# A change to a kernel

A Trainium2 kernel in raw Bass. Each change is traced through the code before it is run; then its result is given, and at the end why.

## The inputs

From the reference program:

~~~python
D_MODEL = 2048
BATCH = 1
SEQ = 256
DEPTH = 2
PLE_DIM = 256
N_EVEN = (DEPTH + 1) // 2
N_ODD = DEPTH // 2
CHUNK = 64
CONV_W = 4
EPS = 1e-6
A_DK = 128
A_WIDTH = D_MODEL // 2
A_HEADS = A_WIDTH // A_DK
A_DV = A_WIDTH // A_HEADS
A_QK = A_HEADS * A_DK
B_WIDTH = D_MODEL // 2
B_BLOCK = 128
B_BLOCKS = B_WIDTH // B_BLOCK
LRU_C = 8.0
C_DK = 128
C_DV = 256
C_WIDTH = D_MODEL
C_HEADS = C_WIDTH // C_DV
C_QK = C_HEADS * C_DK
EVEN_IN = 2 * A_QK + 2 * A_WIDTH + 2 * B_WIDTH
EVEN_MIX = A_WIDTH + B_WIDTH
ODD_IN = 2 * C_QK + 3 * C_WIDTH + 2 * C_HEADS
ODD_MIX = C_WIDTH
N_EVEN_2 = (DEPTH + 1) // 2
N_ODD_2 = DEPTH // 2
N_MEM = 256
ROPE_THETA = 500000.0
ROT_FRAC = 4
Q_BLOCK = 128
MLA_HEADS = 8
MLA_Q_RANK = 512
MLA_KV_RANK = 256
MLA_NOPE = 128
MLA_ROPE = 64
MLA_V = 128
MOBA_HEADS = 8
MOBA_DH = 128
MOBA_BLOCK = 256
MOBA_TOPK = 3
MOBA_QCHUNK = 32
SWA_HEADS = 16
SWA_KV_HEADS = 2
SWA_DH = 64
SWA_WINDOW = 128
DIL_HEADS = 6
DIL_DH = 128
MEM_HEADS = 4
MEM_DH = 128
def setup_inputs(seed=0):
    out = dict(first_inputs(seed))
    for name, value in second_inputs(seed + 1).items():
        if name != "x":
            out[name + "_2"] = value
    return out
def setup_inputs(seed=0):
    import zlib
    import numpy as np
    out = dict(_drawn_inputs(seed))
    spreads = {}
    factors = {'e_norm': 4.604,
     'a_lb_logits': 8.0,
     'a_norm': 7.356,
     'b_conv_b': 3.951,
     'b_b_r': 8.0,
     'b_b_i': 8.0,
     'o_norm': 5.548,
     'c_conv_b': 8.0,
     'c_b_i': 8.0,
     'c_norm': 8.0,
     'ple_norm': 4.487,
     'ev_norm_g_2': 8.0,
     'ev_q_norm_g_2': 8.0,
     'ev_kv_norm_g_2': 8.0,
     'ev_mem_norm_g_2': 8.0,
     'od_norm_g_2': 8.0,
     'od_sinks_2': 48.776,
     'od_mem_norm_g_2': 8.0,
     'final_norm_g_2': 7.852}
    for name, (base, spread) in spreads.items():
        noise = np.random.default_rng([zlib.crc32(name.encode()), seed]).standard_normal(out[name].shape)
        drawn = base * np.exp(spread * noise) if base else spread * noise
        out[name] = __import__('jax').numpy.asarray(drawn.astype(out[name].dtype))
    for name, factor in factors.items():
        out[name] = (out[name] * factor).astype(out[name].dtype)
    return out
~~~

## The kernel

This version passes the check below. Parts that the changes do not touch are left out, as marked.

~~~python
import numpy as np
T = 256
P = 128
D = 2048
KD = D // P
EPS = 1e-6
SLOTS = 4
RAW_SLOTS = 8
CELLS_MAX = 4
PACKED = P // 2
NEG = -1.0e30
def stage_table():
# ... lines 13 to 52 left out
def unit_cells(blocks, nb):
    n = 2 if blocks < 16 else 8 if blocks == 16 else 10
    small, more = divmod(blocks, n)
    out, k = [], 0
    for q in range(n):
        m = small + (q < more)
# ... lines 59 to 131 left out
def build(nc, A, out):
# ... lines 133 to 138 left out
    ADD, SUB, MUL, MAX = ALU.add, ALU.subtract, ALU.mult, ALU.max
# ... lines 140 to 142 left out
    with ctx:
# ... lines 144 to 165 left out
        rs = sb("rs", [P, 5, T])
        RS_LAYER, RS_PLE, RS_Q, RS_MEM, RS_FIRST = range(5)
# ... lines 168 to 172 left out
        small = sb("small", [P, 64])
# ... lines 174 to 181 left out
        ps = ctx.enter_context(nc.psum_tensor("ps", [P, 8, 512], F32))
# ... lines 183 to 211 left out
        sq_ready, sq_added, sums_ready = sem("sq_ready"), sem("sq_added"), sem("sums_ready")
        sq_folded = sem("sq_folded")
        var_ready, std_ready = sem("var_ready"), sem("std_ready")
# ... lines 215 to 254 left out
        for name, squares, additions in (("x", 8, 7), ("ple0", 8, 7), ("h1", 8, 7), ("mem", 8, 7), ("ple1", 8, 7),
                                         ("first", 16, 14), ("cq", 2, 1), ("ckv", 1, 0), ("x3", 8, 7), ("last", 8, 6)):
# ... lines 257 to 275 left out
        ROOTS = {"x": 0, "ple0": 1, "h1": 2, "mem": 3, "ple1": 4, "first": 5, "x2": 6, "cq": 7, "ckv": 8, "x3": 9,
                 "last": 10}
# ... lines 278 to 331 left out
        def wait_lo(eng, st, p, q, back=0):
# ... lines 333 to 338 left out
            last = st.pairs - 1
# ... lines 340 to 342 left out
            count = LO_COUNT[st.unit0 + last * st.upp + q]
            eng.wait_ge(lo_dve if mine else lo_pool, (p + before) * each + (count - last * each))
# ... lines 345 to 438 left out
        def _(pe):
# ... lines 440 to 508 left out
            def sums(name):
                acc, half = square_sums(name)
                if ROOTS[name] and not half:
                    pe.wait_ge(var_ready, ROOTS[name])
                pe.wait_ge(sq_folded, ROOTS[name] + 1)
                mm(ps[:, 7, half * T:half * T + T], ones[:, :], acc[:, 0, :], start=True, stop=True).then_inc(sums_ready, 1)
# ... lines 515 to 522 left out
            def turn_scale(n, *which):
                pe.wait_ge(rs_ready, n)
                for i, scale in enumerate(which):
                    for t in range(2):
                        at = T + 2 * i + t
                        ins = mm(ps[:, 7, at:at + 1], rs[:, scale, t * P:(t + 1) * P], ident[:, 0:1],
# ... lines 529 to 544 left out
            turn_scale(1, RS_LAYER)
# ... lines 546 to 620 left out
            turn_scale(2, RS_LAYER)
# ... lines 622 to 679 left out
            turn_scale(3, RS_LAYER, RS_MEM)
# ... lines 681 to 725 left out
            def attend(couples, gate, a, values_ready, memory_ready=None):
                def chunk(c):
                    p, first, last = gate_chunk(couples, c)
                    product(ST[gate], p, p % 2, units=range(first, last - int(c == len(couples) - 1)))
                scores(couples[0], memory_ready)
                chunk(0)
                for c, heads in enumerate(couples):
# ... lines 733 to 735 left out
                    else:
                        p, _, last = gate_chunk(couples, c)
                        product(ST[gate], p, p % 2, units=range(last - 1, last))
# ... lines 739 to 758 left out
            turn_scale(5, RS_LAYER)
# ... lines 760 to 767 left out
            pe.wait_ge(var_ready, ROOTS["last"])
            pe.wait_ge(sq_added, NORMS["last"][3])
            for b in range(2):
                mm(ps[:, 7, 0:T], ones[:, :], sq_sum[:, b, :], start=(b == 0), stop=False)
            for b in range(2):
                pe.wait_ge(sq_ready, NORMS["last"][2] + b)
                ins = mm(ps[:, 7, 0:T], ones[:, :], sq_own[:, b, :], start=False, stop=(b == 1))
            ins.then_inc(sums_ready, 1)
        @block.scalar
        def _(act):
# ... lines 778 to 809 left out
            def square(name, j, src, gain=None):
# ... lines 811 to 815 left out
                elif name == "last" and static and j == 7:
                    dst = sq_own
                elif static and j == 0:
                    dst = square_sums(name)[0]
                    if name != "x2":
                        act.wait_ge(var_ready, ROOTS[name])
# ... lines 822 to 830 left out
                else:
                    for b in range(2):
                        ins = af(dst[:, b, :], src[:, b, :], ACT.Square, scale=gain[:, b:b + 1])
# ... lines 834 to 836 left out
            def round_h(name, update, j, par, gain):
# ... lines 838 to 847 left out
                else:
                    for b in range(2):
                        ins = af(x[:, ds(j * 2 + b, 1), 0:T], hp[:, b:b + 1, :], ACT.Copy,
                                 scale=cols[:, ds(j * 2 + (COL_AT[gain] + b), 1)])
# ... lines 852 to 854 left out
            def gain_stream(name, j, par, src, gain):
                if not (isinstance(j, int) and j < 2):
                    act.wait_ge(x_ready, j + (XR[name] - 1))
                for b in range(2):
                    ins = af(spare(5 - par)[:, b, :], src[:, b, :], ACT.Copy,
                             scale=cols[:, ds(j * 2 + (COL_AT[gain] + b), 1)])
# ... lines 861 to 863 left out
            def root(name, which):
                act.wait_ge(var_ready, ROOTS[name] + 1)
                af(rs[:, which, :], ps[:, 6, 0:T], ACT.Abs_reciprocal_sqrt).then_inc(std_ready, 1)
# ... lines 867 to 881 left out
            af(small[:, 57:58], ones[:, 0:1], ACT.Copy)
# ... lines 883 to 886 left out
            def lru_sigmoids(n):
# ... lines 888 to 891 left out
                af(ob[:, 8 + n, :], pre[:, 0:T], ACT.Sigmoid, bias=col("b_b_r", 1, n)).then_inc(lr_act, 1)
                af(pre[:, T:2 * T], pre[:, T:2 * T], ACT.Sigmoid, bias=col("b_b_i", 1, n)).then_inc(lr_act, 1)
            def ein_behind(p, par, q):
                if (p, q) == (2, 2):
                    root("x", RS_LAYER)
                if (p, q) == (3, 1):
                    act.wait_ge(par_in, 1)
                    af(small[:, 0:24], small[:, 0:24], ACT.Exp).then_inc(par_exp, 1)
# ... lines 900 to 902 left out
                if p == 9:
# ... lines 904 to 908 left out
                    af(ps[:, 4 + q // 2, q % 2 * T:(q % 2 + 1) * T], r, ACT.Tanh,
                       scale=small[:, 40 + q:41 + q]).then_inc(lr_th, 1)
                    act.wait_ge(lr_th, q + 1)
                    af(r, r, ACT.Exp, scale=small[:, 48 + q:49 + q]).then_inc(lr_a, 1)
# ... lines 913 to 930 left out
            def hgrn_inputs(p, par, q):
                if p == 0 and 1 <= q <= 4:
# ... lines 933 to 935 left out
                    af(spare(4 + c), w[:, 8 + 2 * c:10 + 2 * c, :], ACT.Sigmoid, scale=-1.0).then_inc(hg_sig, 1)
# ... lines 937 to 941 left out
                if 0 <= hd < 8:
                    act.wait_ge(hg_sig, 9 + hd // 2)
                    af(w[:, 8 + hd, :], spare(4 + hd // 2)[:, hd % 2, :], ACT.Ln, bias=small[:, 24 + hd:25 + hd],
                       scale=small[:, 32 + hd:33 + hd]).then_inc(hg_logf, 1)
# ... lines 946 to 955 left out
            def head_roots(c):
                r = w[:, 8 + 2 * c:10 + 2 * c, :]
                act.wait_ge(hn_sums, c + 1)
                step(af(r, spare(HN_BANK[c]), ACT.Abs_reciprocal_sqrt, bias=small[:, 56:57], scale=1.0 / P))
# ... lines 960 to 1043 left out
            def tail(l, norm, gain):
# ... lines 1045 to 1057 left out
                def gate_norm(p, par, q):
                    if isinstance(p, int) and p == 0:
                        if q == 3:
                            round_h(None, so.name, 7, 1, None)
                        if q == 5:
                            root(ple.name, RS_PLE)
# ... lines 1064 to 1092 left out
            def oqk_behind(p, par, q):
                if isinstance(p, int):
                    end_of_gate(p, q, ST["gate0"], "h1", "o_norm")
                    if p == 1 and q == 4:
                        root("h1", RS_LAYER)
# ... lines 1098 to 1104 left out
            def mg_behind(p, par, q):
                if p == 0 and q == 4:
                    conv_sigmoid(7, 1)
                if p == 0 and q == 10:
                    act.wait_ge(mg_in, 1)
                    af(w[:, 36, :], w[:, 36, :], ACT.Exp, scale=-1.0).then_inc(mg_exp, 1)
# ... lines 1111 to 1122 left out
                if p == 1 and q == 13:
                    act.wait_ge(mg_g, 2)
                    af(small[:, 0:16], ps[:, 7, 0:16], ACT.Copy).then_inc(mg_gcols, 1)
# ... lines 1126 to 1128 left out
            stage("ogz", count=4, peel=4, behind=lambda p, par, q: root("mem", RS_MEM) if (p, q) == (2, 6) else None)
# ... lines 1130 to 1143 left out
            for hd in range(8):
                gates_chunk(3 * hd)
                act.wait_ge(ml_mask, hd + 1)
                for kt in range(2):
                    af(sm[:, 0, kt, kt * P:T], sm[:, 0, kt, kt * P:T], ACT.Exp, scale=-1.0,
                       bias=small[:, 8 * kt + hd:8 * kt + hd + 1]).then_inc(ml_e, 1)
                act.wait_ge(ml_s, hd + 1)
                af(ps[:, 5, T:2 * T], ps[:, 5, T:2 * T], ACT.Exp, scale=-2.0).then_inc(ml_e, 1)
# ... lines 1152 to 1157 left out
                af(w[:, 41, :], ps[:, 7, 0:T], ACT.Square, scale=float(np.sqrt(EPS))).then_inc(ml_e, 1)
# ... lines 1159 to 1163 left out
                af(w[:, 41, :], ps[:, 5, 0:T], ACT.Abs_reciprocal_sqrt).then_inc(ml_std, 1)
# ... lines 1165 to 1178 left out
            def evc_behind(p, par, q):
                end_of_gate(p, q, ST["gate1"], "first", "ev_norm")
                if (p, q) == (1, 4):
                    root("first", RS_FIRST)
                if (p, q) == (1, 6):
                    root("x2", RS_LAYER)
                if (p, q) in MEMORY_AT:
                    memory_stream(MEMORY_AT.index((p, q)))
            def rank_gain(name, j, bank, after):
                act.wait_ge(x_ready, after)
                act.wait_ge(pair_out, STORED["evc"] + j + 1)
                for b in range(2):
                    gain = col("ev_q_norm", 1, 2 * j + b) if name == "cq" else col("ev_kv_norm", 1, b)
                    ins = af(spare(bank)[:, b, :], w[:, 29 + 2 * j + b, :], ACT.Copy, scale=gain)
# ... lines 1193 to 1204 left out
            def rank_roots(p, par, q):
                if q == 4:
                    square("ckv", 0, w[:, 33:35, :])
                if q == 11:
                    root("cq", RS_Q)
                if q == 14:
                    root("ckv", RS_KV)
# ... lines 1212 to 1218 left out
            def exps(heads, a, which=(0, 1)):
                for i in which:
                    hd = heads[i]
                    act.wait_ge(at_neg, a + i + 1)
                    s4 = small[:, 16 * i:16 * i + 16]
                    for qt in range(2):
                        probs = ps[:, 4 + i, qt * T:qt * T + keys(hd, qt)]
                        ins = af(probs, probs, ACT.Exp, bias=s4[:, qt:qt + 1],
# ... lines 1227 to 1229 left out
                    if hd["sink"] is not None:
                        ins = af(s4[:, 4:6], s4[:, 0:2], ACT.Exp, bias=col("sinks", 1, hd["sink"]))
# ... lines 1232 to 1241 left out
            def attend(couples, gate, a, then):
                st = ST[gate]
                def chunk(c, start, end):
                    p, first, last = gate_chunk(couples, c)
                    for q in range(first, last)[start:end]:
                        rounded(st, p, q)
                def sigmoid(p):
                    act.wait_ge(pair_out, st.pair0 + p + 1)
                    af(gs[:, (st.pair0 + p) % 2, :, :], ps[:, banks(st, p), 0:T], ACT.Sigmoid).then_inc(g_sig, 1)
                chunk(0, 0, 4)
                exps(couples[0], a, (0,))
                chunk(0, 4, 5)
                exps(couples[0], a, (1,))
                chunk(0, 5, 8)
                for c, heads in enumerate(couples):
                    p, _, last = gate_chunk(couples, c)
                    for start, end in ((0, 2), (2, 4)):
                        if c + 1 < len(couples):
                            chunk(c + 1, start, end)
                        else:
                            for q in range(start, end):
                                rounded(ST[then], 0, q)
                        if start == 0:
                            turned_copy(heads, a + 2 * c)
                    if last == st.upp and heads[0]["sink"] is None:
                        sigmoid(p)
                    if c + 1 < len(couples):
                        for i in range(2):
                            chunk(c + 1, 4 + i, 5 + i)
                            exps(couples[c + 1], a + 2 * c + 2, (i,))
                        if last == st.upp and heads[0]["sink"] is not None:
                            sigmoid(p)
                        chunk(c + 1, 6, 8)
            attend(MLA_COUPLES, "evgate_a", 0, "evmoba")
            stage("evmoba", done=4)
            stage("evmobav", peel=2)
            stage("evmemq", peel=2)
            attend(MOBA_COUPLES, "evgate_b", 8, "evout")
            def evout_behind(p, par, q):
                if q == 5 and not (isinstance(p, int) and p == 0):
                    round_h("x3", "evout", p - 1, par + 1, "od_norm")
                if start_of(p, q, 8):
                    act.wait_ge(at_done, 20)
                    act.dma_start(rope[:], A["rope_od"]).then_inc(rope_loaded, 32)
                    for j in range(2):
                        stream("mem3", j, j)
            def memory3(j, par):
                if isinstance(j, int) and j < 2:
                    act.wait_ge(stream_loaded[par], 16 * ((STREAM["mem3"] + j) // 2 + 1))
                else:
                    act.wait_ge(stream_loaded[par], (j - par) * 8 + 16 * ((STREAM["mem3"] + par) // 2 + 1))
                gain_stream("mem3", j, par, sm[:, par, :, :], "od_mem_norm")
            def x3_norm(p, par, q):
                if isinstance(p, int) and p == 0 and q == 5:
                    round_h("x3", "evout", 7, 1, "od_norm")
                if isinstance(p, int) and p == 1 and q == 3:
                    root("x3", RS_LAYER)
                if q == 7:
                    if isinstance(p, int) and p == 1:
                        act.wait_ge(sq_added, NORMS["x3"][3])
                    memory3(p, par)
                    act.wait_ge(gained, p + (GAIN["mem3"] + 1))
                    stream("mem3", p + 2, par)
            def last_norm(p, par, q):
                if q == 5 and not (isinstance(p, int) and p == 0):
                    square_last(p - 1)
                    gain_last(p - 1)
            def square_last(j):
                act.wait_ge(pair_out, j + (ST["odout"].pair0 + 1))
                square("last", j, h[:, ds(j * 2, 2), :])
            def gain_last(j):
                act.wait_ge(sq_ready, j + (NORMS["last"][0] + 1))
                for b in range(2):
                    ins = af(h[:, ds(j * 2 + b, 1), :], h[:, ds(j * 2 + b, 1), :], ACT.Copy,
                             scale=cols[:, ds(j * 2 + (COL_AT["final_norm_2"] + b), 1)])
                    if b == 0:
                        step.post(ins)
                ins.then_inc(h_gained, 1)
            stage("evout", done=4, behind=evout_behind, peel=3)
            stage("odin", count=6, peel=2, behind=x3_norm)
            stage("odin", first=6, count=8, peel=2, behind=lambda p, par, q: memory3(p, par) if q == 7 else None)
            stage("odin", first=8, peel=2)
            stage("odkey")
            stage("odv")
            stage("odw")
            stage("odmemq", peel=2)
            stage("odmem", peel=2)
# ... lines 1329 to 1338 stand in the diff
                if b == 0:
                    step.post(ins)
            ins.then_inc(h_gained, 1)
        @block.vector
        def _(dve):
            step = Steps(dve, dve_step)
            tt, ts, stt, cp = (nc.vector.tensor_tensor, nc.vector.tensor_scalar, nc.vector.scalar_tensor_tensor,
                               nc.vector.tensor_copy)
            def split(src, gain, x, kt, count):
                if gain is not None:
                    step(tt(tb[:, :, :], src, wide(gain, 2), MUL))
                    src = tb[:, :, :]
                hi = x[:, ds(kt, 2), 0:T]
                step(cp(hi, src))
                tt(x[:, ds(kt, 2), T:2 * T], src, hi.bitcast(F32), SUB).then_inc(x_ready, 1)
                dve.wait_ge(x_ready, count)
            def lower(st, p, par):
                if isinstance(p, int) and p < st.lo_from:
                    return
                assert isinstance(p, int) or loop_first[0] >= st.lo_from or not st.lo_dve
                for q in st.lo_dve:
                    at, slot, n, unit, _ = unit_of(st, p, par, q)
                    dve.wait_ge(act_rounded, unit + 1)
                    tt(w_lo[:, slot, 0:n], raw[:, at, 0:n], w_hi[:, slot, 0:n].bitcast(F32), SUB).then_inc(lo_dve, 1)
            def halves_of(st, p, par):
                if st.name == "ein" and isinstance(p, int) and p == 0:
                    dve.wait_ge(unit_used, FRONT.index((0, st.upp - 1)) + 1)
                else:
                    dve.wait_ge(unit_used, p * st.upp + (st.unit0 + st.upp))
                return ps[:, banks(st, par), 0:T], ps[:, banks(st, par), T:2 * T]
            def sums_of(st, p, par):
                a, b = halves_of(st, p, par)
                n = b.shape[1]
                step(ts(tb[:, 0:n, :], b, 1.0, None, MUL))
                step(tt(a, a, tb[:, 0:n, :], ADD))
                return a
            def take(st, p, par, dst, scale):
                tt(dst, sums_of(st, p, par), along(rs[:, scale, :], st.nb), MUL).then_inc(pair_out, 1)
            def store(name, buf, at, scale, first=0, count=None, adding=None, behind=0):
                st = ST[name]
                def pair(p, par):
                    dst = buf[:, ds(p * st.nb + at, st.nb), :]
                    lower(st, p, par)
                    take(st, p, par, dst, scale)
                    if adding:
                        add_squares(adding, p - behind)
                count = st.pairs if count is None else count
                peel = max(first, min(count, st.lo_from)) if st.lo_dve else first
                for p in range(first, peel):
                    pair(p, p % st.turn)
                pairs_loop(dve, count, pair, peel, steps=step, per=2, turn=st.turn)
                dve.wait_ge(pair_out, STORED[name] + count)
            def root(name, which, width):
                half = square_sums(name)[1]
                dve.wait_ge(sums_ready, ROOTS[name] + (2 if name in ("first", "cq") else 1))
                ts(ps[:, 6, 0:T], ps[:, 7, half * T:half * T + T], 1.0 / width, EPS, MUL, ADD).then_inc(var_ready, 1)
                dve.wait_ge(std_ready, ROOTS[name] + 1)
                newton(rs[:, which, :], ps[:, 6, 0:T], ps[:, 6, T:2 * T], name in ("x", "h1", "ckv", "x3"))
            def add_squares(name, j):
                at, added, _, _ = NORMS[name]
                n, second = (2, int(name == "x2")) if name in ("first", "x2") else (1, 0)
                acc = square_sums(name)[0]
                dve.wait_ge(sq_ready, j * n + (at + second + 1))
                tt(acc, acc, sq_second if second else sq_next, ADD).then_inc(sq_added, 1)
                dve.wait_ge(sq_added, j * n + (added + second + 1 - n))
            def fold_squares(name):
                acc = square_sums(name)[0]
                if name == "ckv":
                    dve.wait_ge(sq_ready, NORMS["ckv"][2])
                tt(acc[:, 0, :], acc[:, 0, :], acc[:, 1, :], ADD).then_inc(sq_folded, 1)
            def lower_x(src, x, kt, count, gain=None):
                hi, lo = (x[:, ds(kt, 2), half * T:(half + 1) * T] for half in range(2))
                if gain is None:
                    tt(lo, src, hi.bitcast(F32), SUB).then_inc(x_ready, 1)
                else:
                    for b in range(2):
                        one = (x[:, ds(kt + b, 1), half * T:(half + 1) * T] for half in range(2))
                        hi, lo = one
                        ins = stt(lo, src[:, b:b + 1, :], cols[:, ds(kt + (COL_AT[gain] + b), 1)], hi.bitcast(F32),
                                  MUL, SUB)
# ... lines 1419 to 1427 left out
            def newton(r, v, t, tell=False):
                step(tt(t, v, r, MUL))
                step(stt(t, t, -0.5, r, MUL, MUL))
                if tell:
                    told[0] += 1
                    stt(r, t, 1.5, r, ADD, MUL).then_inc(rs_ready, 1)
                    dve.wait_ge(rs_ready, told[0])
                else:
                    step(stt(r, t, 1.5, r, ADD, MUL))
# ... lines 1437 to 1441 left out
            def log1p(y, zs, p, bank=6):
# ... lines 1443 to 1450 left out
                for k in range(9, 0, -1):
                    step(stt(p, p, 1.0 / (2 * k + 1), zz, ADD, MUL))
                step(stt(p, p, 1.0, z, ADD, MUL))
# ... lines 1454 to 1465 left out
            root("x", RS_LAYER, D)
            dve.wait_ge(cols_loaded, 16)
            l0, l1, lam = col("a_lb0"), col("a_lb1"), col("b_lambda")
            oml = small[:, 32:40]
            r_, ig = ob[:, 8:16, :], ob[:, 16:24, :]
            y_lru = w[:, 32:40, :]
            def bounds_in():
                step(tt(small[:, 24:32], l0, l1, MAX))
                step(tt(small[:, 0:8], l0, small[:, 24:32], SUB))
                step(tt(small[:, 8:16], l1, small[:, 24:32], SUB))
                step(stt(small[:, 40:48], lam, -1.0, lam, MUL, MAX))
                ts(small[:, 16:24], small[:, 40:48], -1.0, None, MUL).then_inc(par_in, 1)
            def bounds_out():
                dve.wait_ge(par_exp, 1)
                step(tt(small[:, 8:16], small[:, 0:8], small[:, 8:16], ADD))
                step(nc.vector.reciprocal(small[:, 8:16], small[:, 8:16]))
                step(tt(small[:, 24:32], small[:, 0:8], small[:, 8:16], MUL))
                step(ts(small[:, 32:40], small[:, 24:32], -1.0, 1.0, MUL, ADD))
                log1p(small[:, 16:24], small[:, 0:8], small[:, 40:48], 5)
                step(ts(small[:, 0:8], lam, -1.0, 0.0, MUL, MAX))
                step(tt(small[:, 40:48], small[:, 40:48], small[:, 0:8], ADD))
                step(ts(small[:, 40:48], small[:, 40:48], 8.0, None, MUL))
                ts(small[:, 48:56], small[:, 40:48], -1.0, None, MUL).then_inc(par_done, 1)
                step(tt(col("ev_norm"), col("ev_norm"), col("final_norm"), MUL))
            def convolve_block(n):
# ... lines 1491 to 1495 left out
                for k in (2, 1):
                    s = 3 - k
                    step(stt(acc[:, s:T], xb_[:, 0:T - s], tap(k), acc[:, s:T], MUL, ADD))
                step.post(stt(xc[:, 3:T], xb_[:, 0:T - 3], tap(0), acc[:, 3:T], MUL, ADD))
# ... lines 1500 to 1504 left out
            def values(name, p, scale, *runs):
# ... lines 1506 to 1508 left out
                for t in range(2):
                    at = 0
                    for k, (block, n) in enumerate(runs):
                        ins = ts(w[:, block:block + n, t * P:(t + 1) * P],
                                 ps[:, 2 * par + t, at * P:(at + n) * P].rearrange("p (a b) -> p a b", b=P),
                                 rst[:, scale + t:scale + t + 1], None, MUL)
# ... lines 1515 to 1525 left out
            for p in range(12):
                at = 32 + 2 * p if p < 4 else 2 * p - 8
                if p:
                    take(ST["ein"], p, p % 2, w[:, at:at + 2, :], RS_LAYER)
                    dve.wait_ge(pair_out, STORED["ein"] + p + 1)
                if p == 1:
                    dve.wait_ge(pair_out, STORED["ein"] + 1)
                    step(tt(w[:, 32:34, :], w[:, 32:34, :], along(rs[:, RS_LAYER, :], 2), MUL))
# ... lines 1534 to 1553 left out
                if p == 9:
                    for c in range(4):
                        dve.wait_ge(lr_th, 2 * c + 2)
                        dve.wait_ge(lr_sq, c + 1)
                        stt(spare(4 + c), ob[:, 24 + 2 * c:26 + 2 * c, :], 1.0, spare(4 + c), ADD, MUL).then_inc(lr_fix, 1)
# ... lines 1559 to 1584 left out
            def differences(g, level):
# ... lines 1586 to 1598 left out
                else:
                    def last(c):
                        return bv[:, :, 64 * c + 63:64 * c + 64].to_broadcast([P, n, 64])
                    step.post(cp(ev[:, :, 128:192], bv[:, :, 128:192]))
                    step.post(tt(ev[:, :, 192:256], bv[:, :, 192:256], last(2), ADD))
                    step.post(tt(ev[:, :, 64:128], last(1), bv[:, :, 64:128], SUB))
                    step(tt(ev[:, :, 0:64], last(0), bv[:, :, 0:64], SUB))
                    ins = tt(ev[:, :, 0:64], ev[:, :, 0:64], last(1), ADD)
# ... lines 1607 to 1643 left out
            def results(slot):
                p = ZX_END.get(slot - 1)
                if p is not None:
                    buf, at = (w, 24) if p < 2 else (ob, 28) if p < 6 else (w, 16)
                    store("einz", buf, at, RS_LAYER, p, p + 1)
            def mixed(g, k):
                dve.wait_ge(hn_gate, 2 * g + k + 1)
                for j in range(2):
                    hd = 4 * g + 2 * k + j
                    ins = stt(w[:, hd, :], spare(6 + k)[:, j, :], col("a_norm", 1, hd), w[:, 24 + hd, :], MUL, MUL)
# ... lines 1654 to 1656 left out
            def head_out(c):
                v, r, yc = spare(HN_BANK[c]), w[:, 8 + 2 * c:10 + 2 * c, :], w[:, 2 * c:2 * c + 2, :]
                dve.wait_ge(hn_std, c + 1)
                step(stt(v, v, P * EPS, roots_squared(c), ADD, MUL))
                step(stt(v, v, -3.0 * P, r, ADD, MUL))
                dve.wait_ge(hn_mix, c + 1)
                stt(v, v, -0.5 / P, yc, MUL, MUL).then_inc(hn_y, 1)
# ... lines 1664 to 1671 left out
            step(nc.vector.memset(small[:, 56:57], EPS))
# ... lines 1673 to 1710 left out
            store("einz", w, 16, RS_LAYER, 7, 8)
# ... lines 1712 to 1731 left out
            def tail(l, x_h, x_next, gain_next, x_next_buf):
# ... lines 1733 to 1747 left out
                root(f"ple{l}", RS_PLE, D)
                sg = ST[f"gate{l}"]
                def gate_pair(p, par, pl=w, pl_at=16):
# ... lines 1751 to 1755 left out
                    for b in range(2):
                        step.post(stt(a[:, b:b + 1, :], a[:, b:b + 1, :],
# ... lines 1758 to 1760 left out
                    step(tt(a, a, along(rs[:, RS_PLE, :], 2), MUL))
# ... lines 1762 to 1779 left out
            root("h1", RS_LAYER, D)
            def convolve(p, par):
                for b in range(2):
# ... lines 1783 to 1786 left out
                    for k in (2, 1):
                        sh = 3 - k
                        step(stt(acc[:, :, sh:T], src[:, :, 0:T - sh], tap(k), acc[:, :, sh:T], MUL, ADD))
                    stt(acc[:, :, 3:T], src[:, :, 0:T - 3], tap(0), acc[:, :, 3:T], MUL, ADD).then_inc(cv_pre, 1)
# ... lines 1791 to 1795 left out
            def oqk_pair(p, par):
                take(ST["oqk"], p, par, w[:, ds(p * 2, 2), :], RS_LAYER)
# ... lines 1798 to 1814 left out
            tt(w[:, 32:33, :], a, along(rs[:, RS_LAYER, :], 1), MUL).then_inc(pair_out, 1)
# ... lines 1816 to 1820 left out
            stt(t1, gx, -1.0, gx, MUL, MAX).then_inc(mg_in, 1)
# ... lines 1822 to 1847 left out
            store("ogz", oa, 0, RS_LAYER, 0, 2)
            root("mem", RS_MEM, D)
            store("ogz", oa, 0, RS_LAYER, 2, 3)
# ... lines 1851 to 1858 left out
            for hd in range(8):
# ... lines 1860 to 1862 left out
                store("ogz", oa, 0, RS_LAYER, 3 + 3 * hd // 2, 4 + 3 * hd // 2)
# ... lines 1864 to 1866 left out
                step.post(stt(pt[:, 0, 0, :], ps[:, 4, 0:T], float(P) ** -0.5, sm[:, 0, 0, :], MUL, MUL))
                stt(pt[:, 0, 1, P:T], ps[:, 4, T + P:2 * T], float(P) ** -0.5, sm[:, 0, 1, P:T], MUL,
# ... lines 1869 to 1877 left out
                step(ts(den, den, DEN_MAX, EPS, ALU.min, MUL))
                dve.wait_ge(ml_sq, hd + 1)
                tt(pt[:, 1, 0, :], pt[:, 1, 0, :], pt[:, 1, 1, :], ADD).then_inc(ml_sq_sum, 1)
                if hd % 2:
                    store("ogz", oa, 0, RS_LAYER, 3 + (3 * hd + 1) // 2, 4 + (3 * hd + 1) // 2)
                dve.wait_ge(ml_e, 4 * hd + 4)
                step(stt(w[:, 43, :], den, 1.0 / DEN_MAX, r, MAX, MAX))
                dve.wait_ge(ml_sums, hd + 1)
                stt(v, ps[:, 7, T:2 * T], 1.0 / (2 * P), w[:, 43, :], MUL, ADD).then_inc(ml_var, 1)
                dve.wait_ge(ml_std, hd + 1)
                newton(r, v, t)
                for b in range(2):
                    ins = stt(w[:, 16 + 2 * hd + b, :], ps[:, 6, b * T:(b + 1) * T], col("c_norm", 1, 2 * hd + b), r,
# ... lines 1891 to 1895 left out
            store("ogz", oa, 0, RS_LAYER, 15, 16)
# ... lines 1897 to 1901 left out
            root("first", RS_FIRST, D)
            rf, rl, v, t = rs[:, RS_FIRST, :], rs[:, RS_LAYER, :], ps[:, 6, 0:T], ps[:, 6, T:2 * T]
            step(tt(v, ps[:, 7, T:2 * T], rf, MUL))
            step(stt(v, v, 1.0 / D, rf, MUL, MUL))
            ts(v, v, EPS, None, ADD).then_inc(var_ready, 1)
            dve.wait_ge(std_ready, ROOTS["x2"] + 1)
            step(tt(t, v, rl, MUL))
            step(stt(t, t, -0.5, rl, MUL, MUL))
            step(stt(t, t, 1.5, rl, ADD, MUL))
            told[0] += 1
            tt(rl, t, rf, MUL).then_inc(rs_ready, 1)
            dve.wait_ge(rs_ready, told[0])
            for p in range(3):
                store("evc", w, 29, RS_LAYER, p, p + 1)
# ... lines 1916 to 1920 left out
            def rope_tables(kind, scale, n=1):
                t = rope[:, kind:kind + n, :, :].rearrange("p a b c -> p (a b) c")
                step(tt(t, t, along(rs[:, scale, :], 2 * n), MUL))
# ... lines 1924 to 1943 left out
            step(tt(a, a, along(rs[:, RS_LAYER, :], 1), MUL))
# ... lines 1945 to 1957 left out
            root("cq", RS_Q, 512)
            root("ckv", RS_KV, 256)
# ... lines 1960 to 1962 left out
            for p in range(6):
# ... lines 1964 to 1967 left out
                tt(w[:, 2 * p - 4:2 * p - 2, :], one_bank(uq, p), along(rs[:, RS_Q, :], 2), MUL).then_inc(pair_out, 1)
                dve.wait_ge(pair_out, uq.pair0 + p + 1)
            turned_scale(4, RST_KV)
            for p in range(4):
                ukv, at = ST["ukv"], 12 + 2 * p
                dve.wait_ge(unit_used, ukv.unit0 + (p + 1) * ukv.upp)
                tt(w[:, at:at + 2, :], one_bank(ukv, p), along(rs[:, RS_KV, :], 2), MUL).then_inc(pair_out, 1)
# ... lines 1975 to 1977 left out
            def softmax_in(heads, a):
                for i, hd in enumerate(heads):
                    s4 = small[:, 16 * i:16 * i + 16]
                    dve.wait_ge(at_s, a + i + 1)
                    top, negate = (s4[:, 0:2], True) if hd["sink"] is None else (ps[:, 4 + i, P:P + 2], False)
                    if hd["mask"] is None:
                        step(ts(ps[:, 4 + i, :], ps[:, 4 + i, :], hd["scale"], None, MUL))
                        ins = nc.vector.tensor_reduce(top, spare(4 + i), AX, MAX, negate=negate)
                    else:
                        for qt in range(2):
                            n = keys(hd, qt)
                            of = ps[:, 4 + i, qt * T:qt * T + n]
                            step.post(stt(of, of, hd["scale"], masks[:, hd["mask"], qt, 0:n], MUL, ADD))
# ... lines 1991 to 2002 left out
            def softmax_out(heads, a):
                for i, hd in enumerate(heads):
                    s4 = small[:, 16 * i:16 * i + 16]
# ... lines 2006 to 2030 left out
            def gate_scale(st, p, a):
                tt(a, a, along(rs[:, RS_LAYER, :], 2), MUL).then_inc(pair_out, 1)
# ... lines 2033 to 2044 left out
            def attend(couples, gate, a, x_at, x_count):
# ... lines 2046 to 2049 left out
                for c, heads in enumerate(couples):
                    p, _, last = gate_chunk(couples, c)
                    gated, with_sink = last == st.upp, heads[0]["sink"] is not None
# ... lines 2053 to 2066 left out
                        unsplit = None
                    if gated:
                        dve.wait_ge(at_done, a + 2 * c + 2)
                        gate_product(st, p, heads[-1]["gate"])
                        if with_sink and couples[c + 1][0]["sink"] is not None:
                            unsplit = p
                        else:
                            gate_split(st, p, x_at + 2 * p, x_count + p + 1)
            rope_tables(1, RS_LAYER)
            attend(MLA_COUPLES, "evgate_a", 0, 0, XR["y2"])
            for p in range(8):
                lower(ST["evmoba"], p, p % 2)
                take_rope(ST["evmoba"], p, w[:, 2 * p:2 * p + 2, :], 1, 16)
            for p in range(2):
                values("evmobav", p, RST_X2, (16 + 4 * p, 4))
            store("evmemq", w, 24, RS_LAYER)
            attend(MOBA_COUPLES, "evgate_b", 8, 8, XR["y2"] + 4)
            def add_out(name, x_next, gain):
                st = ST[name]
                def pair(p, par):
                    lower(st, p, par)
                    hp = h[:, ds(p * 2, 2), :]
                    if x_next:
                        for b in range(2):
                            step.post(stt(hp[:, b:b + 1, :], hp[:, b:b + 1, :],
                                          cols[:, ds(p * 2 + (COL_AT["final_norm"] + b), 1)],
                                          rs[:, RS_FIRST:RS_FIRST + 1, :], MUL, MUL))
                        step.wait()
                    a, b = halves_of(st, p, par)
                    step(tt(hp, b, hp, ADD))
                    if x_next:
                        tt(a, a, hp, ADD).then_inc(new_h, 1)
                        dve.wait_ge(hi_ready, p + (HN[name] + 1))
                        lower_x(a, xa, p * 2, p + (XR[x_next] + 1), gain)
                        if isinstance(p, int) and p == 0:
                            dve.wait_ge(sq_ready, NORMS[norm][0] + 1)
                        else:
                            add_squares(norm, p)
                        ts(hp, a, 1.0, None, MUL).then_inc(pair_out, 1)
                    else:
                        tt(hp, a, hp, ADD).then_inc(pair_out, 1)
                        if not (isinstance(p, int) and p < 2) and not (isinstance(p, int) and p == 7):
                            add_squares(norm, p - 1)
                norm = x_next or "last"
                pair(0, 0)
                pair(1, 1)
                pairs_loop(dve, 8 if x_next else 7, pair, 2, steps=step, per=4 if x_next else 1, turn=st.turn)
                if not x_next:
                    add_squares(norm, 6)
                    bank = banks(st, 1).start
                    for b in range(2):
                        hb = h[:, 14 + b, :]
                        dve.wait_ge(unit_used, st.unit0 + 7 * st.upp + (5, 10)[b])
                        step(tt(hb, ps[:, bank + b, T:2 * T], hb, ADD))
                        tt(hb, ps[:, bank + b, 0:T], hb, ADD).then_inc(pair_out, 1)
            add_out("evout", "x3", "od_norm")
            fold_squares("x3")
            odin = ST["odin"]
            first = sums_of(odin, 0, 0)
            root("x3", RS_LAYER, D)
            dve.wait_ge(rope_loaded, 32)
            rope_tables(0, RS_LAYER)
            for p in range(10):
                lower(odin, p, p % 2)
                if 0 < p < 8:
                    split_gained("mem3", p, p % 2, xb)
                if p == 0:
                    take_rope(odin, p, w[:, 0:2, :], 0, 8, first)
                    split_gained("mem3", 0, 0, xb)
                else:
                    at = 2 * p + 2 * int(p > 3)
                    take_rope(odin, p, w[:, at:at + 2, :], int(p > 3), 16 if p > 3 else 8)
                if p == 2:
                    rope_tables(1, RS_LAYER)
            take_rope(ST["odkey"], 0, w[:, 8:9, :], 0, 8)
            turned_scale(5, RST_X3)
            values("odv", 0, RST_X3, (22, 4))
            values("odw", 0, RST_X3, (26, 2), (9, 1))
            store("odmemq", w, 28, RS_LAYER)
            store("odmem", w, 32, RS_MEM)
            values("odmemv", 0, RST_MEM, (36, 4))
            attend(OD_COUPLES, "odgate", 20, 0, XR["y3"])
            add_out("odout", None, "final_norm_2")
            root("last", RS_LAYER, D)
            for k, (a, b) in enumerate(OUT_PIECES):
                dve.wait_ge(h_gained, b // 2)
                tt(h[:, a:b, :], h[:, a:b, :], along(rs[:, RS_LAYER, :], b - a), MUL).then_inc(h_ready, 1)
def _head(qk, v, o, mask, scale, gate=None, sink=None):
    return dict(qk=qk, v=v, o=o, mask=mask, scale=scale, gate=gate, sink=sink)
def _couples(heads):
    return [heads[i:i + 2] for i in range(0, len(heads), 2)]
PE_ORDER = np.arange(64).reshape(2, 2, 16).transpose(1, 0, 2).reshape(-1)
MLA_COUPLES = _couples([
    _head([(i, 12 + i, 0, 128), (8 + i // 2, (28, 43)[i % 2], 0, 128)], (20 + i, 0, 128, 0), i, 1, 192.0 ** -0.5,
          gate=(i - 1, i) if i % 2 else None) for i in range(8)])
MOBA_COUPLES = _couples([
    _head([(i, 8 + i, 0, 128)], (16 + i, 0, 128, 0), i, 1, 128.0 ** -0.5,
          gate=(i - 1, i) if i % 2 else None) for i in range(8)] + [
    _head([(24 + i, 35 + i, 0, 128)], (39 + i, 0, 128, 0), 24 + i, None, 128.0 ** -0.5,
          gate=(24 + i - 1, 24 + i) if i % 2 else None) for i in range(4)])
OD_COUPLES = _couples([
    _head([(j, 8, 64 * g, 64)], (9, 64 * g, 64, 64 * g), j, 2, 64.0 ** -0.5, sink=j + 8 * g,
          gate=(j - 1, j) if j % 2 and g else None) for j in range(8) for g in range(2)] + [
    _head([(10 + i, 16 + i, 0, 128)], (22 + i, 0, 128, 0), 10 + i, 3, 128.0 ** -0.5,
          gate=(10 + i - 1, 10 + i) if i % 2 else None) for i in range(6)] + [
    _head([(28 + i, 32 + i, 0, 128)], (36 + i, 0, 128, 0), 28 + i, None, 128.0 ** -0.5,
          gate=(28 + i - 1, 28 + i) if i % 2 else None) for i in range(4)])
def keys(hd, qt):
    return P if hd["mask"] is not None and qt == 0 else T
def first_query(hd, kt):
    return P if hd["mask"] is not None and kt == 1 else 0
def gate_chunk(couples, c):
    shared = [h[-1]["gate"] is None for h in couples]
    p = sum(h[-1]["gate"] is not None for h in couples[:c])
    if shared[c]:
        return p, 0, 4
    if c and shared[c - 1]:
        return p, 4, 8
    return p, 0, 8
def constants():
    f = np.float32
    ident = np.eye(P, dtype=f)
    gsel = np.zeros((P, 2, P), f)
    for i in range(8):
        gsel[ROW_I + i, 0, i] = 1.0
        gsel[ROW_F + i, 1, i] = -1.0
    pos = np.arange(T)
    q, k = pos[:, None], pos[None, :]
    def rows(m):
        return m.reshape(2, P, T).transpose(1, 0, 2)
    causal = np.where(k <= q, 0.0, NEG)
    swa = np.where((q - k >= 0) & (q - k <= 127), 0.0, NEG)
    hits = ((q >= k) & (q - k <= 128)).astype(int)
    for dil in (4, 16):
        hits = hits + ((q >= k) & ((q - k) % dil == 0) & ((q - k) // dil <= 128))
    dil = np.where(hits > 0, np.log(np.maximum(hits, 1)), NEG)
    mlstm = np.where(q >= k, -NEG, 0.0) * (q != k)
    mlstm = np.where(k >= q, 0.0, -NEG)
    masks = np.stack([rows(mlstm), rows(causal), rows(swa), rows(dil)], 1).astype(f)
    s, t = np.arange(P)[:, None], np.arange(P)[None, :]
    lvl = np.zeros((P, 4, 2, P), f).reshape(P, 8, P)
    lvl[:, 0, :] = s == t
    for level in range(1, 8):
        size = 2 ** level
        lvl[:, level, :] = (s // size == t // size) & (s % size < size // 2) & (t % size >= size // 2)
    def rope(width, dim, order=None):
        inv = (f(1.0) / np.power(f(500000.0), np.arange(0, dim, 2, dtype=f) / f(dim))).astype(f)
        ang = (np.arange(T, dtype=f)[:, None] * inv[None, :]).astype(f)
        c, sn = np.cos(ang).astype(f).T, np.sin(ang).astype(f).T
        cos, sin = np.ones((P, T), f), np.zeros((P, T), f)
        for at in range(0, P, width):
            hf = dim // 2
            cos[at:at + hf] = c
            cos[at + hf:at + dim] = c
            sin[at:at + hf] = -sn
            sin[at + hf:at + dim] = sn
        table = np.stack([cos, sin], 1)
        return table if order is None else table[np.concatenate([order, width + order])]
    kinds = [rope(64, 64, PE_ORDER), rope(128, 32), rope(64, 16), rope(128, 32)]
    out = dict(ident=ident, gsel=gsel, masks=masks, lvl=lvl.reshape(P, 4, T))
    for name, a, b in (("ev", 0, 1), ("od", 2, 3)):
        out["rope_" + name] = np.stack([kinds[a], kinds[b]], 1)
    return out
def channel_cols(v):
    v = np.asarray(v)
    return np.ascontiguousarray(v.reshape(-1, P).T)
def token_blocks(x):
# ... lines 2234 to 2248 left out
def layout(i):
# ... lines 2250 to 2281 left out
    W["ogz"] = o[:, 4096:8192].reshape(D, 2, 8, 256).transpose(0, 2, 1, 3).reshape(D, 4096)
    g = np.zeros((D, PACKED), np.float32)
# ... lines 2284 to 2309 left out
def kernel(**inputs):
# ... lines 2311 to 2321 left out
    return got.transpose(1, 0, 2).reshape(D, T).T.reshape(1, T, D)
~~~

## The check

Each version is built for the chip and then run in the instruction-level simulator with its race detector on. The run must end, and the outputs must be finite and agree with the reference within bounds. A version can fail by a data race, a semaphore race, a deadlock, NaN or inf, wrong values, a read of memory that it has not written, or a refusal by the build. The simulator fills memory that was never written with NaN and refuses most reads of bytes that still belong to an earlier tile.

## Change 1, to the kernel above

~~~diff
--- before.py
+++ after.py
@@ -1329,10 +1329,13 @@
             stage("odmemv")
             attend(OD_COUPLES, "odgate", 20, "odout")
             stage("odout", done=4, behind=last_norm, peel=3)
+            af(small[:, 57:58], small[:, 56:57], ACT.Abs_reciprocal_sqrt)
             for b in range(2):
                 act.wait_ge(pair_out, ST["odout"].pair0 + 8 + b)
                 af(sq_own[:, b, :], h[:, 14 + b, :], ACT.Square).then_inc(sq_ready, 1)
-            root("last", RS_LAYER)
+            act.wait_ge(sums_ready, ROOTS["last"] + 1)
+            af(rs[:, RS_LAYER, :], ps[:, 7, 0:T], ACT.Abs_reciprocal_sqrt, bias=small[:, 56:57],
+               scale=1.0 / D).then_inc(std_ready, 1)
             act.wait_ge(sq_ready, NORMS["last"][2] + 1)
             for b in range(2):
                 ins = af(h[:, 14 + b, :], h[:, 14 + b, :], ACT.Copy, scale=col("final_norm_2", 1, 14 + b))
~~~

### Trace

1. The diff has one hunk, on the Activation queue after `stage("odout", ...)`.
   - A new one-column `af(small[:, 57:58], small[:, 56:57], ACT.Abs_reciprocal_sqrt)` is added.
   - `root("last", RS_LAYER)` is removed. With it go `act.wait_ge(var_ready, ROOTS[name] + 1)`, the read of `ps[:, 6, 0:T]`, and an activation that increments `std_ready`.
   - A wait `sums_ready >= 11` takes its place, followed by a read of `ps[:, 7, 0:T]` with bias `small[:, 56:57]` and scale 1/D. It writes `rs[:, RS_LAYER, :]` and increments `std_ready`.
   - The Vector and PE queues are unchanged.

2. The added column operation. Who wrote column 56? `step(nc.vector.memset(small[:, 56:57], EPS))`, whose value `head_roots` already uses as a bias. Later printed writes to `small` stay below it: softmax uses `small[:, 16 * i:16 * i + 16]` with i = 0, 1, hence columns 0 to 31, and the gates use 0 to 15. Many `pair_out` waits lie between the memset and this read. Column 57 was written earlier by the same engine, from `ones`. The shape is [128, 1] to [128, 1] and legal. The printed lines close this.

3. The `sums_ready` count. `sums` increments once per name, and ROOTS numbers eleven names 0 to 10. For "first" (5), Vector waits for 7, which covers x2; for "cq" (7) it waits for 9, which covers ckv. So "last" brings the count to 11. PE's final `ins.then_inc(sums_ready, 1)` follows four matmuls into `ps[:, 7, 0:T]`, and matmuls complete in program order. They need both `sq_own` squares, issued just before the new wait on Activation, so nothing cycles.

4. Values. The old path was `ts(..., 1.0 / width, EPS, MUL, ADD)` into bank 6, then the reciprocal root. The new path computes func(sum/2048 + EPS), the same quantity. No arithmetic fault appears.

5. Overwriting `rs[:, RS_LAYER, :]`. Could an earlier reader still be active? Vector's `gate_scale` and the `store` takes increment `pair_out`, and Activation has waited for `ST["odout"].pair0 + 9`, which is later. PE's `turn_scale(5, RS_LAYER)` precedes the matmul that raises `sums_ready`. Both readers are finished.

6. Bank 7 reads. Vector's `dve.wait_ge(sums_ready, ROOTS[name] + ...)` also passes at 11, so Vector's `ts` and Activation's new read can touch the same bank and quadrants together. The Trainium skill on PSUM says that even read against read collides on the chip. Both are reads, though, so there is no conflict over the bytes; whether the simulator reports this is not settled by the printed lines.

7. What did the removed wait also order? Vector's `root` runs:
   `ts(ps[:, 6, 0:T], ps[:, 7, ...], 1.0 / width, EPS, MUL, ADD).then_inc(var_ready, 1)`
   `dve.wait_ge(std_ready, ROOTS[name] + 1)`
   `newton(rs[:, which, :], ps[:, 6, 0:T], ps[:, 6, T:2 * T], ...)`.
   `newton` opens with `step(tt(t, v, r, MUL))`, which reads v = `ps[:, 6, 0:T]`, the bytes `ts` wrote. Before the change, the completion of `ts` raised `var_ready` to 11, Activation waited for 11, and only then raised `std_ready` to 11. Vector's wait therefore implied that its own `ts` had completed.

8. After the change `std_ready` reaches 11 from `sums_ready` alone. Does anything else hold `tt` until `ts` has landed? Vector has no wait on `var_ready` here. `ts` is not passed through `step`, and the `tt` is built as the argument of `step(...)`, so a wait made inside `step` follows it. PE's last `var_ready` wait is for 10. No chain is left.

9. Does queue order on Vector suffice? The Trainium skill's Vector page says that the drain does not make a same-engine read-after-write safe, and that AWS's compiler treats it as needing a semaphore. The kernel keeps to this elsewhere, for example with `dve.wait_ge(rs_ready, told[0])` after its own increment. So the write of `ps[:, 6, 0:T]` by `ts` and its read by `tt` are unordered.

10. The other ten names still pass through `root` and keep their chain; x2 also keeps its Activation wait. The fault is confined to "last".

11. Weighing: the counts, the values, column 56 and the `rs` overwrite hold. The missing order between `ts` and `newton`'s first read stands on every schedule, and a race detector should report it near the end of the run. The shared bank 7 read is a second, less certain concern of the same class. The forecast is a data race.

Verdict before the run: it fails with a data race (chance of passing: 10 in 100).

### Result

The version failed with a data race.

~~~text
PsumBankConflict: PSUM bank conflict (core 0): Activation READ(ps) and the earlier DVE READ(ps) both use PSUM bank 7, partitions 0-31, and nothing orders them: the earlier instruction is DVE instruction #1822 and engine Activation is only synchronized with DVE instructions through #1821.
Prior Instruction I-27080 : DVE TensorScalarPtr wait:S[sums_ready]>=11 out=[dt.float32@ps_set+3072:[[4096, 128], [1, 256]]] in=[dt.float32@ps_set+3584:[[4096, 128], [1, 256]], 0.00048828125, 0.000001] op0=AluOpType.mult reverse0=False op1=AluOpType.add reverse1=False apply_transpose=False is_tensor_scalar_addr=False is_scalar_tensor_tensor=False is_tensor_tensor_scan=False negate_second_output=False  update:S[var_ready]++1
Current Instruction I-22820 : ACT Activation wait:S[sums_ready]>=11 out=[dt.float32@rs_set:[[1280, 128], [1, 256]]] in=[dt.float32@ps_set+3584:[[4096, 128], [1, 256]], dt.float32@small_set+56:[[64, 128], [1, 1]], 0.00048828125, 0] func=ActivationFunctionType.Abs_reciprocal_sqrt  update:S[std_ready]++1
~~~

## Trying a fix

Step 6 found this: I-27080 is Vector's `ts` (#1822), I-22820 the new Activation read, both released by `sums_ready` 11 into bank 7. A repair that keeps both reads must order them; with `ts` kept, steps 7 to 9 also require `ts` complete before `newton`. Delaying Vector keeps Activation's direct root.

~~~diff
--- before.py
+++ after.py
@@ -1395,6 +1395,8 @@
                 half = square_sums(name)[1]
                 dve.wait_ge(sums_ready, ROOTS[name] + (2 if name in ("first", "cq") else 1))
+                if name == "last":
+                    dve.wait_ge(std_ready, ROOTS[name] + 1)
                 ts(ps[:, 6, 0:T], ps[:, 7, half * T:half * T + T], 1.0 / width, EPS, MUL, ADD).then_inc(var_ready, 1)
-                dve.wait_ge(std_ready, ROOTS[name] + 1)
+                dve.wait_ge(var_ready if name == "last" else std_ready, ROOTS[name] + 1)
                 newton(rs[:, which, :], ps[:, 6, 0:T], ps[:, 6, T:2 * T], name in ("x", "h1", "ckv", "x3"))
             def add_squares(name, j):
~~~

For `last`, `std_ready` 11 places Activation's bank 7 read before `ts`, and `var_ready` 11 places `ts` before `newton`. Activation needs neither later Vector result, so no cycle forms. Counts stay at 11, and PE's `var_ready` wait for 10 precedes the sums. The other roots keep their order. The remaining risk is a conflict in left-out lines around the tail that the first report hid. Chance of passing: 91 in 100.

The patched version passed the check.

The run confirms that the patched version passes the check; it was not run on a chip. The patch orders both pairs: the bank 7 reads now follow one another, and `newton` waits for `ts`. It gives up the overlap of `ts` with Activation's root, while Activation still reads the sums directly. The wait on `var_ready` was not tested alone, so the run does not prove that the check needs it.

## Why change 1 failed

Two engines' accesses to one PSUM bank and quadrant need an order even when both are reads; the message applies that rule, and the Trainium skill's PSUM page states it. Before the change Activation read bank 6, and only after `var_ready` had reached 11.

A chip is at risk too: that page says that overlapping ScalarE and VectorE reads there raise `PSUM_COLLISION` and mostly return wrong data (this kernel on a chip: not run).

The trace in hindsight. The forecast of a data race was right, but it was decided mainly on another pair: steps 7 to 9 and 11 rank the bank 6 dependence of `newton` on `ts` first. Step 6 had named the reported pair.

Step 11 calls it "a second, less certain concern"; the message reports exactly that. Step 6's "whether the simulator reports this is not settled by the printed lines" was fair: the check's list names data races and no bank conflict, and only the result shows that a PSUM bank conflict counts as one.

The bank 6 fault is likely real from the printed lines and the Vector page, but no run showed it: the check stopped earlier, and the patched version orders both pairs. The counts in step 3 hold.

To carry over. When a change moves an access to a PSUM bank that another engine also reads or writes, check that something orders the two wherever they share a quadrant: even two reads collide if they overlap in time, and waiting for the same semaphore count does not order them. Also check what a removed wait gave back to the other engine.
